# A change to a kernel

A Trainium2 kernel in raw Bass. Each change is traced through the code before it is run; then its result is given, and at the end why.

## The inputs

From the reference program:

~~~python
D_MODEL = 2048
BATCH = 1
SEQ = 256
DEPTH = 2
CHUNK = 64
N_MIXERS = 3
EPS = 1e-6
DA_HEAD_DIM = 128
DA_HEADS = D_MODEL // (2 * DA_HEAD_DIM)
DA_VALUE_DIM = 2 * DA_HEAD_DIM
Q_BLOCK = 128
S5_GROUP = 16
S5_GROUPS = D_MODEL // S5_GROUP
S5_STATE = 64
S5_DT_MIN = 0.001
S5_DT_MAX = 0.1
RET_QK_DIM = 256
RET_HEADS = D_MODEL // RET_QK_DIM
RET_V_DIM = 2 * RET_QK_DIM
ROPE_BASE = 10000.0
D_FF = 4 * D_MODEL
N_A = (DEPTH + N_MIXERS - 1) // N_MIXERS
N_B = (DEPTH + N_MIXERS - 2) // N_MIXERS
N_C = DEPTH // N_MIXERS
F32 = jnp.float32
DEPTH_2 = 1
FOX_HEAD_DIM = 128
FOX_WIDTH = D_MODEL // 2
FOX_HEADS = FOX_WIDTH // FOX_HEAD_DIM
RWKV_HEAD_DIM = 64
RWKV_WIDTH = D_MODEL // 2
RWKV_HEADS = RWKV_WIDTH // RWKV_HEAD_DIM
DECAY_LORA = max(32, int(round(D_MODEL ** 0.5 * 1.8 / 32)) * 32)
AAA_LORA = max(32, int(round(D_MODEL ** 0.5 * 1.8 / 32)) * 32)
RMS_EPS = 1e-6
GN_EPS = 64e-5
L2_EPS = 1e-12
FOX_COLS = sum(FOX_SIZES)
RWKV_COLS = sum(RWKV_SIZES)
def setup_inputs(seed=0):
    out = dict(first_inputs(seed))
    for name, value in second_inputs(seed + 1).items():
        if name != "x":
            out[name + "_2"] = value
    return out
def setup_inputs(seed=0):
    import zlib
    import numpy as np
    out = dict(_drawn_inputs(seed))
    spreads = {}
    factors = {'a_subln': 3.411,
     'b_a_re': 64.0,
     'b_a_im': 30.12,
     'b_log_dt': 36.576,
     'b_b_re': 41.192,
     'b_b_im': 44.288,
     'b_c_re': 42.984,
     'b_c_im': 45.912,
     'fox_forget_bias_2': 21.92,
     'rwkv_w2_2': 4.965,
     'rwkv_a0_2': 5.784,
     'rwkv_r_k_2': 3.746,
     'rwkv_ln_w_2': 4.389,
     'rwkv_ln_b_2': 8.0}
    for name, (base, spread) in spreads.items():
        noise = np.random.default_rng([zlib.crc32(name.encode()), seed]).standard_normal(out[name].shape)
        drawn = base * np.exp(spread * noise) if base else spread * noise
        out[name] = __import__('jax').numpy.asarray(drawn.astype(out[name].dtype))
    for name, factor in factors.items():
        out[name] = (out[name] * factor).astype(out[name].dtype)
    return out
~~~

## The kernel

This version passes the check below. Parts that the changes do not touch are left out, as marked.

~~~python
import math
from contextlib import ExitStack
import concourse.bass as bass
from concourse import mybir
F32 = mybir.dt.float32
F32R = mybir.dt.float32r
U16 = mybir.dt.uint16
ALU = mybir.AluOpType
ACT = mybir.ActivationFunctionType
AX = mybir.AxisListType.X
P = 128
S = 256
MT = S // P
D = 2048
KT = D // P
NW = 512
UK = 2
# ... lines 18 to 37 left out
F_SCALE = F_HD ** -0.5
R_HD = 64
R_HEADS = H1 // R_HD
R_PAIRS = R_HEADS // 2
LORA = 96
LC = F_HEADS + 2 * LORA
GN_EPS = 64e-5
L2_EPS = 1e-12
# ... lines 46 to 51 stand in the diff
S5_PAIRS = S5_GROUPS // 2
TWO_PI_A = 6.28125
TWO_PI_B = 8117.0 / 2 ** 22
TWO_PI_C = 2 * math.pi - TWO_PI_A - TWO_PI_B
ROUND = 1.5 * 2 ** 23
PI_BELOW = 3.1415925
S5_STEPS = 41
S5_PHASES = 35
# ... lines 60 to 85 left out
    def mark(self, sem, ins, *name):
        self.passed += 1
        assert self.value[name] == self.passed, (name, self.passed, self.value[name])
        ins.then_inc(sem, 1)
# ... lines 90 to 124 left out
        sums, turns, probs, scores = n >= 3, 2 <= n <= F_ITEMS + 1, 1 <= n <= F_ITEMS, n < F_ITEMS
# ... lines 126 to 133 left out
def rwkv_steps():
    pe, act, dve = [], [], [("one",)]
    for m in range(MT):
# ... lines 137 to 142 left out
        dve += [("kkh", m), ("rh", m), ("bh", m), ("kh", m), ("bt", m), ("kt", m)]
        dve += [("zz", i) for i in range(MT)] * (m == 0)
    ends = [[("mu", m), ("nm", m), ("yc", m), ("y2", m), ("vs", m), ("bv", m), ("sr", m), ("yn", m), ("yw", m),
# ... lines 146 to 148 left out
    for m in range(MT):
# ... lines 150 to 152 left out
        dve += [(name, m, k) for k in range(2) for name in ("gi", "x0", "xi")] + [("xt", m, k) for k in range(2)]
        for lv in range(1, LEVELS + 2):
            for k in range(2):
                pe += [("G", m, lv, k)] if lv <= LEVELS else []
                pe += [("H", m, lv, k)]
                dve += [("Q", m, lv, k, i) for i in range(2)] if lv <= LEVELS else []
                dve += early[lv] if m and k and lv in early else []
# ... lines 160 to 172 stand in the diff
    return pe, act, dve
def s5_steps():
    pe, act, dve, pool = [], [("p", 0)], [], []
    for k in range(S5_B + 5):
        turns, states = [("u0", k), ("u", k)] * (k < S5_B), [("g", k - 1)] * (1 <= k <= S5_B)
        pe += (states + turns if k < 4 else turns + states) + [("y", k - 4)] * (4 <= k < S5_B + 4)
        pe += [("h", (k - 6) // 2)] * (k >= 6 and k % 2 == 0)
# ... lines 180 to 203 left out
def build(nc, I, out):
    with ExitStack() as ctx:
# ... lines 206 to 214 left out
        def at(region, offset_kib, name, shape, dt=F32):
# ... lines 216 to 259 left out
        FW = at("mix", 16, "FW", [P, S5_HP, 2, 5 * S5_C])
# ... lines 261 to 299 left out
        kr = at("hid", 8, "kr", [P, MT, H1])
        vr = at("hid", 16, "vr", [P, MT, H1])
        zb = at("hid", 24, "zb", [P, MT, H1])
        kkrT = [at("mix", 16 * m, f"kkrT{m}", [P, R_PAIRS, 2, P]) for m in range(MT)]
# ... lines 304 to 313 left out
        bt = [at("mix", 36, "bt0", [P, H1]), at("gain", 4, "bt1", [P, H1])]
        par = at("gain", 0, "par", [P, H1])
        tmp = at("gain", 4, "tmp", [P, H1])
        A4 = [at("xt", 8 + 16 * e, f"A4{e}", [P, 8, 4, TC]) for e in range(2)]
# ... lines 318 to 321 left out
        nU = [at("mix", 32, "nU0", [P, H1]), at("hid", 0, "nU1", [P, H1])]
        nW = at("mix", 40, "nW", [P, H1])
        MM = at("mix", 44, "MM", [P, 2, R_PAIRS, R_HD])
        ST = at("gain", 0, "ST", [P, 2, R_PAIRS, R_HD])
        yy = [at("hid", 4, "yy0", [P, H1]), at("mix", 32, "yy1", [P, H1])]
# ... lines 327 to 353 left out
        lamT = sb("lamT", [P, MT, R_PAIRS, 2])
# ... lines 355 to 373 left out
        RPE, RACT, RDVE = Steps(rpe_names), Steps(ract_names), Steps(rdve_names)
# ... lines 375 to 405 left out
        acc = [[ctx.enter_context(nc.psum_tensor(f"acc{a}{m}", [P, NW], F32)) for m in range(MT)] for a in range(2)]
# ... lines 407 to 481 left out
        shift_mul = sem("shift_mul")
# ... lines 483 to 489 left out
        r_pe, r_act, r_dve = sem("r_pe"), sem("r_act"), sem("r_dve")
# ... lines 491 to 501 left out
        def _(sp):
# ... lines 503 to 524 left out
            def stream_mlp(w1, w2, lead, tail=None):
# ... lines 526 to 533 left out
                for b in range(FB):
# ... lines 535 to 541 left out
                    for v in range(4):
                        for p in range(UNITS):
# ... lines 544 to 548 left out
                            rows = w2[b * D + j * UK * P:b * D + (j + 1) * UK * P, c * NW:(c + 1) * NW]
# ... lines 550 to 593 left out
            for q in range(QT):
                cols = slice(q * NW, (q + 1) * NW)
                sp.dma_start(X[:, :, cols], I["x"][0].rearrange("(m p) n -> p m n", p=P)[:, :, cols]).then_inc(x_in[q], 16)
                if q:
                    sp.dma_start(gain[:, cols], I["norm_mix"][0:1, cols].broadcast_to([P, NW])).then_inc(gain_first[q], 16)
# ... lines 599 to 644 left out
            for j in range(UNITS):
                if j == 5:
                    turn_fox(2)
                rows = w[j * UK * P:(j + 1) * UK * P]
                sp.wait_ge(split_done, c0 * UNITS + j + 1)
                sp.dma_start(raw[:, j % RAW, :, 0:F_HEADS],
                             rows[:, 4 * H1:4 * H1 + F_HEADS].rearrange("(k p) n -> p k n", p=P)).then_inc(raw_in[j % RAW], 16)
                sp.dma_start(raw[:, j % RAW, :, F_HEADS:LC],
                             rows[:, 8 * H1 + F_HEADS:8 * H1 + LC].rearrange("(k p) n -> p k n", p=P)).then_inc(raw_in[j % RAW], 16)
# ... lines 654 to 673 left out
        def _(pool):
# ... lines 675 to 738 left out
            def s5_tables():
# ... lines 740 to 785 left out
                def squared():
                    nonlocal e0, flip
                    new = epow[:, flip]
                    flip = 1 - flip
                    ta, tb = ptmp[:, 0, 0:2 * S5_PAIRS].rearrange("p (c n) -> p c n", c=2), ptmp[:, 1, 0:S5_PAIRS]
# ... lines 791 to 801 left out
                for a in range(2):
                    for lvl in range(3):
                        w = 1 << lvl
                        sh = [P, 2, S5_PAIRS, w]
                        old, new = powr[:, a, :, :, 0:w], powr[:, a, :, :, w:2 * w]
                        by = [e0[:, c].unsqueeze(1).unsqueeze(3).broadcast_to(sh) for c in range(2)]
                        ta, tb = [ptmp[:, c, 0:2 * S5_PAIRS * w].rearrange("p (c n w) -> p c n w", c=2, w=w) for c in range(2)]
# ... lines 809 to 840 left out
                ta, tb = four(tmul[:, 0]), four(tmul[:, 1])
                for i in range(S5_PAIRS // 8):
                    b = i % 2
                    pairs = slice(8 * i, 8 * i + 8)
# ... lines 845 to 852 left out
                    pool.dma_start(r_dram[:, pairs], tmade[:, b]).then_inc(phases_out[b], 16)
                    g, e = i // S5_L, i % S5_L
                    rows = slice(64 * g + 16 * e, 64 * g + 16 * e + 16)
                    src = k_dram.rearrange("h q (a g c) n -> g c (h q a) n", a=4, g=2)[g][:, :, 0:(S5_L - e) * S5_C]
                    pool.dma_start(Tt[rows, :, e * S5_C:], src).then_inc(toep_in, 16)
                    if i == 5:
                        pool.dma_start(gain[:], norms[2].broadcast_to([P, D])).then_inc(gain_in, 16)
                for b in range(2):
                    pool.wait_ge(phases_out[b], 16 * 4)
                for q in range(QT):
                    h, cols = q // 2, slice((q % 2) * NW, (q % 2 + 1) * NW)
                    for m in range(MT):
                        pool.wait_ge(xn_done, MT * (QT * 2 + q) + m + 1)
                        rows = slice(64 * h + 32 * m, 64 * h + 32 * m + 32)
                        for e in range(S5_L):
                            pool.dma_start(U2[rows, e, cols], xn[e:P:S5_L, m, q * NW:(q + 1) * NW]).then_inc(u_in[q], 16)
# ... lines 869 to 940 left out
            def previous_tokens():
                for n in range(8):
# ... lines 943 to 947 left out
                    if n:
                        pool.dma_start(mixmu[:], I["rwkv_shift_mix_2"][:, n * NW:(n + 1) * NW].broadcast_to([P, NW])).then_inc(mixmu_in, 16)
            def delta_parameters():
                def bcast(name, dst, s):
                    pool.dma_start(dst, I[name].broadcast_to([P, H1])).then_inc(s, 16)
# ... lines 953 to 960 left out
                for m in range(MT):
                    if m:
                        pool.wait_ge(r_dve, RDVE["kt", m - 1])
                        bcast("rwkv_k_k_2", par[:], r_par_in)
                    pool.wait_ge(r_dve, RDVE["kk0", m])
                    bcast("rwkv_k_a_2", par[:], r_par_in)
                    pool.wait_ge(r_dve, RDVE["ka", m])
                    pool.dma_start(par[:], I["rwkv_r_k_2"].rearrange("o h n -> o (h n)").broadcast_to([P, H1])).then_inc(r_par_in, 16)
                pool.wait_ge(r_pe, RPE["L", 0])
                bcast("rwkv_ln_w_2", lnw[:], r_ln_in)
                bcast("rwkv_ln_b_2", lnb[:], r_ln_in)
            for n, g in enumerate(norms):
# ... lines 973 to 980 left out
                if n and n != 2:
                    pool.dma_start(gain[:], g.broadcast_to([P, D])).then_inc(gain_in, 16)
                if n == 4:
                    pool.dma_start(gain2[:], I["norm_gain_2"][0:1].broadcast_to([P, D])).then_inc(gain_in, 16)
# ... lines 985 to 997 left out
        def _(pe):
            t = Tally()
            def product(c, fill, par, aH, aL, mid=None, first=None, n=NW, between=None, slots=SLOTS):
                pe.wait_ge(acc_free, fill * 2 + 2)
                for j in range(UNITS):
# ... lines 1003 to 1009 left out
                    for u in range(UK):
                        k = j * UK + u
                        for m in range(MT):
                            rows, bank = slice(m * P, m * P + P), acc[par][m][:, 0:n]
# ... lines 1014 to 1016 left out
                    for u in range(UK):
                        k = j * UK + u
                        for m in range(MT):
                            rows, bank = slice(m * P, m * P + P), acc[par][m][:, 0:n]
# ... lines 1021 to 1060 left out
            def mlp(after=None, tail=False):
# ... lines 1062 to 1065 left out
                def paired(b, after, by_pe):
                    c, fill = b * 8 + (c0 + 4), b * 8 + (f0 + 4)
                    for p, (h, j) in enumerate(PAIRED):
# ... lines 1069 to 1077 left out
                        for u in range(UK):
                            k = j * UK + u
                            for m in range(MT):
                                rows, bank = slice(m * P, m * P + P), acc[h][m][:]
# ... lines 1082 to 1084 left out
                        for u in range(UK):
                            k = j * UK + u
                            for m in range(MT):
                                rows, bank = slice(m * P, m * P + P), acc[h][m][:]
# ... lines 1089 to 1321 left out
            def first_unit(j):
# ... lines 1323 to 1326 left out
                for u in range(UK):
                    k = GLU_FIRST[j] * UK + u
                    for m in range(MT):
                        rows = slice(m * P, m * P + P)
# ... lines 1331 to 1333 left out
                for u in range(UK):
                    k = GLU_FIRST[j] * UK + u
                    for m in range(MT):
                        rows = slice(m * P, m * P + P)
# ... lines 1338 to 1439 left out
            C = [tp[0], tp[1], wk[0], wk[1]]
            C = [b[:].rearrange("p a s -> p (a s)") for b in C]
            B = [acc[0][0], acc[0][1], acc[1][0], acc[1][1]]
            B = [b[:] for b in B] + C
            def wait(name_act=None, name_dve=None):
                if name_act:
                    pe.wait_ge(r_act, RACT[name_act])
                if name_dve:
                    pe.wait_ge(r_dve, RDVE[name_dve])
            def prep_lin(m):
                pe.wait_ge(r_low_in[m], 64)
                wait(name_dve=("one",))
                if m:
                    wait(("T", m - 1, 7))
# ... lines 1454 to 1459 left out
                RPE.mark(r_pe, last, "lin", m)
            def prep_cum(m):
                wait(name_dve=("sgL", m))
                wait(("siga", m))
# ... lines 1464 to 1469 left out
                RPE.mark(r_pe, last, "cum", m)
            def prep_tot(m):
                wait(("E3", m))
                for p in range(R_PAIRS):
                    last = nc.tensor.matmul(C[3][:, 2 * p:2 * p + 2], sg[m][:, p * P:p * P + P], tot[:], start=True, stop=True)
                RPE.mark(r_pe, last, "tot", m)
            def prep_turn(m, part):
                wait(("T", m, 3) if part else ("E3", m))
                pairs = ((kkh[m][:], "kkh"), (rr[:, m], "rh")) if part else ((E1[m][:], "bh"), (E2[m][:], "kh"))
                for i, (src, name) in enumerate(pairs):
                    wait(name_dve=(name, m))
                    for q in range(2):
                        if not part and i and q:
                            wait(("lam", m))
# ... lines 1484 to 1486 left out
                        RPE.mark(r_pe, last, "T", m, 4 * part + 2 * i + q)
# ... lines 1488 to 1508 left out
            pe.wait_ge(r_act, RACT["T", 1, 7])
# ... lines 1510 to 1512 left out
            half = [slice(0, TC), slice(TC, P)]
            quads = [(a, b) for a in range(2) for b in range(2)]
            heads = sorted(range(R_HEADS), key=lambda h: (h % 8, h))
            nat = lambda h: 2 * (h % 8) + h // 8
            head = lambda h: slice(nat(h) * R_HD, (nat(h) + 1) * R_HD)
            place = lambda p, c, lv: half[1 - c] if p % 2 and lv in (2, 4) else half[c]
            for m in range(MT):
                for j in range(4):
# ... lines 1521 to 1527 stand in the diff
                        pe.wait_ge(group_free, t.group + 6)
                    b0 = (0, 2, 6, 4)[j]
                    for pp in range(2):
                        for v in range(2):
                            for e, c in quads:
                                p = 2 * j + pp
                                o = B[b0 + e][half[c], (2 * pp + v) * P:(2 * pp + v + 1) * P]
                                last = nc.tensor.matmul(o, bkT[m][half[e], p, v, half[c]], kkrT[m][half[e], p, :, half[c]],
                                                        start=True, stop=True)
                    RPE.mark(r_pe, last, "A", m, j)
                wait(name_dve=("A", m, 1, 1))
                for p in range(R_PAIRS):
                    for e, c in quads:
                        last = nc.tensor.matmul(B[2 * e][half[c], p * TC:(p + 1) * TC], kkrT[m][half[e], p, 0, half[c]],
                                                bkT[m][half[e], p, 0, half[c]], start=True, stop=True)
                RPE.mark(r_pe, last, "L", m)
                wait(name_dve=("A", m, 3, 1))
                for h in range(R_HEADS):
                    for c in range(2):
                        last = nc.tensor.matmul(B[6 + h // 8][half[c], (h % 8) * TC:(h % 8 + 1) * TC], A4[h // 8][half[c], h % 8, 2],
                                                vr[half[c], m, head(h)], start=True, stop=True)
                RPE.mark(r_pe, last, "AV", m)
                for lv in range(LEVELS + 1):
                    q = QO[m] if lv % 2 else QE
                    for k in range(2):
                        if lv:
                            wait(("H", m, lv, k, 1), ("Q", m, lv, k, 1))
                        else:
                            wait(("AV", m, 1) if k else None, ("xi", m, k))
                        if lv < LEVELS:
                            for p in range(8):
                                cols = slice((p // 2) * TC, (p // 2 + 1) * TC)
                                for c in range(2):
                                    r = place(p, c, lv)
                                    g = XG[k][r, p, 1] if lv else A4[k][r, p, 0]
                                    last = nc.tensor.matmul(B[2 * k + p % 2][place(p, c, lv + 1), cols], g, q[r, 8 * k + p],
                                                            start=True, stop=True)
                            RPE.mark(r_pe, last, "G", m, lv + 1, k)
                        for p in range(8):
                            for c in range(2):
                                r = place(p, c, lv)
                                if 0 < lv < LEVELS - 1:
                                    x, cols = XG[k][r, p], slice((p // 2) * P, (p // 2 + 1) * P)
                                else:
                                    x, cols = XG[k][r, p, 0] if lv else A4[k][r, p, 0], slice((p // 2) * TC, (p // 2 + 1) * TC)
                                last = nc.tensor.matmul(B[4 + 2 * k + p % 2][place(p, c, lv + 1), cols], q[r, 8 * k + p], x,
# ... lines 1574 to 1639 stand in the diff
                pe.wait_ge(mix_done, 2 * c + 2)
                turn_stg(g0 + 2 * c, c % 2)
            for c in range(4):
                for j in range(UNITS):
                    par = j // HALF
                    if j % HALF == 0:
                        pe.wait_ge(acc_free, (f0 + 2 * c + par) * 2 + 2)
                        if par and c:
                            mixed_turn(c - 1)
                        elif par:
                            pe.wait_ge(r_dve, RDVE["ob", 1])
# ... lines 1651 to 1656 left out
                    for u in range(UK):
                        k = j * UK + u
                        for m in range(MT):
                            rows, bank = slice(m * P, m * P + P), acc[par][m][:]
                            nc.tensor.matmul(bank, xH[:, k, rows], wH[:, j % SPLIT, u], start=k % 8 == 0, stop=False)
                            nc.tensor.matmul(bank, xL[:, k, rows], wH[:, j % SPLIT, u], start=False, stop=False)
                    pe.wait_ge(split_done, (c0 + c) * UNITS + (j + 1 + RAW))
                    for u in range(UK):
                        k = j * UK + u
                        for m in range(MT):
                            rows, bank = slice(m * P, m * P + P), acc[par][m][:]
                            last = nc.tensor.matmul(bank, xH[:, k, rows], wL[:, j % SPLIT, u], start=False, stop=k % 8 == 7)
# ... lines 1669 to 1679 left out
            def last_high(j, m):
                for u in range(UK):
                    k, rows = j * UK + u, slice(m * P, m * P + P)
                    nc.tensor.matmul(acc[1][m][:], hH[:, k, rows], wH[:, j % SPLIT, u], start=k == 0, stop=False)
                    nc.tensor.matmul(acc[1][m][:], hL[:, k, rows], wH[:, j % SPLIT, u], start=False, stop=False)
            def last_low(j, m):
                for u in range(UK):
                    k, rows = j * UK + u, slice(m * P, m * P + P)
                    last = nc.tensor.matmul(acc[1][m][:], hH[:, k, rows], wL[:, j % SPLIT, u], start=False, stop=k == KT - 1)
# ... lines 1689 to 1707 left out
        def _(act):
            t = Tally()
            def split(c, half, small=False, units=None):
                for j in units or range(half * HALF, half * HALF + HALF):
# ... lines 1712 to 1715 left out
                    nc.scalar.copy(wH[:, j % SPLIT, :, 0:n], raw[:, j % RAW, :, 0:n]).then_inc(high_done, 1)
# ... lines 1717 to 1761 left out
            def high(n, nh, bank, dst):
                act.wait_ge(group_done, n + 1 - t.missed)
                nc.scalar.copy(dst, tp[bank][:]).then_inc(group_high, 1)
# ... lines 1765 to 1788 left out
            def lead_high(q):
                if q < QT - 1 and t.norm > 1:
                    act.wait_ge(lead_in[q], 16 * (LEADS.index(t.norm - 1) + 1))
                for g in (2 * q, 2 * q + 1):
                    if q < QT - 1 and t.norm > 1:
                        nc.scalar.copy(xH[:, 2 * g:2 * g + 2], xT[:, 2 * g:2 * g + 2]).then_inc(group_high, 1)
# ... lines 1795 to 1814 left out
            def mlp(after=None, ready=added, tail=False):
# ... lines 1816 to 1818 left out
                def block_of(b, after=None, entry=False, tail=False, by_pe=False):
# ... lines 1820 to 1822 left out
                    def turned(c):
                        act.wait_ge(turned_in[c], b * 16 + 16 * (n0 + 1))
                        for g in range(2):
                            two = slice(4 * c + 2 * g, 4 * c + 2 * g + 2)
                            nc.scalar.copy(hH[:, two], hT[:, two]).then_inc(group_high, 1)
                    def halves(c):
# ... lines 1829 to 1831 left out
                        for m in range(MT):
                            act.wait_ge(acc_free, b * 16 + (2 * (f0 + c) + 5 + m))
                            nc.scalar.copy(halved_rows[:, m], halves_of(stg[:, 0, m])).then_inc(halved_first, 1)
# ... lines 1835 to 1885 left out
            act.dma_start(lamv[:], I["a_lambda"].rearrange("o a d -> o (a d)").broadcast_to([P, 4 * DA_HD])).then_inc(lam_in, 16)
            act.dma_start(subg[:], I["a_subln"].broadcast_to([P, DA_VD])).then_inc(lam_in, 16)
# ... lines 1888 to 1904 left out
            def qk_turned(w, kind):
                for g in range(2):
# ... lines 1907 to 1909 left out
                    nc.scalar.copy(dst[:, k:k + 2], tp[g][:]).then_inc(group_free, 1)
# ... lines 1911 to 1929 left out
            def turned_probs(i):
# ... lines 1931 to 1934 left out
                nc.scalar.copy(pT[:, i % 2].rearrange("p k q -> p (k q)")[:, 0:nk], tp[i % 2][:, 0, 0:nk]).then_inc(group_free, 1)
# ... lines 1936 to 2034 left out
            nc.scalar.copy(rs4, tp[0][:, 0, 0:S5_L]).then_inc(rs_in, 1)
# ... lines 2036 to 2078 left out
            for k in range(S5_B + 5):
# ... lines 2080 to 2090 left out
                if k >= 6 and k % 2 == 0:
                    j = (k - 6) // 2
                    act.wait_ge(group_done, n0 + j + 1 - t.missed)
                    nc.scalar.copy(hH[:, j:j + 9:8], acc[1][1][:].rearrange("p (k s) -> p k s", k=2)).then_inc(group_high, 1)
# ... lines 2095 to 2127 left out
            act.dma_start(mixmu[:], I["rwkv_shift_mix_2"][:, 0:NW].broadcast_to([P, NW])).then_inc(f_in, 16)
            act.dma_start(lmu[:], I["rwkv_shift_mix_2"][:, 4 * H1:].broadcast_to([P, 2 * LORA])).then_inc(f_in, 16)
            act.dma_start(fbias[:], I["fox_forget_bias_2"].broadcast_to([P, F_HEADS])).then_inc(f_in, 16)
# ... lines 2131 to 2212 left out
            C = [tp[0], tp[1], wk[0], wk[1]]
            C = [b[:].rearrange("p a s -> p (a s)") for b in C]
            B = [acc[0][0], acc[0][1], acc[1][0], acc[1][1]]
            B = [b[:] for b in B] + C
            halves = [slice(0, NW), slice(NW, H1)]
            def factor(name, dst, bank, m):
                nc.scalar.activation(dst[:, halves[0]], C[bank], ACT.Exp, scale=NEG_DECAY)
                RACT.mark(r_act, nc.scalar.activation(dst[:, halves[1]], C[bank + 1], ACT.Exp, scale=NEG_DECAY), name, m)
            def prep_slot(p):
                if p == 2:
                    RACT.mark(r_act, nc.scalar.copy(decayR[:], decay[:]), "decay")
# ... lines 2224 to 2226 left out
                if s == 1:
                    act.wait_ge(r_pe, RPE["lin", m])
                    if m:
                        act.wait_ge(r_dve, RDVE["zz", 1])
                    nc.scalar.activation(sg[m][:, halves[0]], C[0], ACT.Sigmoid)
                    RACT.mark(r_act, nc.scalar.activation(sg[m][:, halves[1]], C[1], ACT.Sigmoid), "sigw", m)
                    act.wait_ge(r_act, RACT["sigw", m])
                    RACT.mark(r_act, nc.scalar.copy(sgH[m][:], sg[m][:]), "sgH", m)
                    nc.scalar.activation(sa[m][:, halves[0]], C[2], ACT.Sigmoid)
                    RACT.mark(r_act, nc.scalar.activation(sa[m][:, halves[1]], C[3], ACT.Sigmoid), "siga", m)
                    if m == 0:
                        act.wait_ge(shift_out, 17)
                        for i in range(MT):
                            RACT.mark(r_act, nc.scalar.activation(zs[:, i], zb[:, i], ACT.Sigmoid), "sz", i)
                if s == 2:
                    act.wait_ge(r_dve, RDVE["kks", m])
                    RACT.mark(r_act, nc.scalar.activation(rsm[:, 1], rsm[:, 0], ACT.Sqrt), "sqrt", m)
                if s == 3:
                    act.wait_ge(r_dve, RDVE["sum", m, 1])
                    RACT.mark(r_act, nc.scalar.activation(E2[m][:], E1[m][:], ACT.Exp, scale=-NEG_DECAY), "E2", m)
                    RACT.mark(r_act, nc.scalar.activation(E1[m][:], E1[m][:], ACT.Exp, scale=NEG_DECAY), "E1", m)
                    act.wait_ge(r_dve, RDVE["bon", m])
                    factor("E0", bt[m], 0, m)
                    factor("E3", par, 2, m)
                if s == 5:
                    act.wait_ge(r_pe, RPE["tot", m])
                    RACT.mark(r_act, nc.scalar.activation(lamT[:, m].rearrange("p a c -> p (a c)"), C[3][:, 0:2 * R_PAIRS], ACT.Exp), "lam", m)
                if s in (7, 9):
                    if s == 7:
                        act.wait_ge(r_dve, RDVE["bt", m])
                    for i in range(2 * s - 14, 2 * s - 10):
                        dst = (bkT if i < 4 else kkrT)[m][:, 4 * (i % 2):4 * (i % 2) + 4, (i // 2) % 2]
                        act.wait_ge(r_pe, RPE["T", m, i])
                        RACT.mark(r_act, nc.scalar.copy(dst, C[i % 4].rearrange("p (a t) -> p a t", a=4)), "T", m, i)
# ... lines 2261 to 2267 left out
            def end(m):
                act.wait_ge(r_dve, RDVE["vs", m])
                RACT.mark(r_act, nc.scalar.activation(rsm[:, 5], rsm[:, 4], ACT.Sqrt, bias=gn_eps, scale=1.0 / R_HD), "sd", m)
            for m in range(MT):
                act.wait_ge(r_pe, RPE["AV", m])
                for e in range(2):
                    RACT.mark(r_act, nc.scalar.copy(AV[:, 8 * e:8 * e + 8].rearrange("p a s -> p (a s)"), B[6 + e]), "AV", m, e)
                for lv in range(1, LEVELS + 2):
                    for k in range(2):
                        act.wait_ge(r_pe, RPE["H", m, lv, k])
                        for i in range(2):
                            x, b = XG[k].rearrange("p (a i) v t -> p a i v t", i=2)[:, :, i], B[4 + 2 * k + i]
                            if 1 < lv < LEVELS:
                                h = nc.scalar.copy(x.rearrange("p a v t -> p a (v t)"), b.rearrange("p (a w) -> p a w", a=4))
                            else:
                                h = nc.scalar.copy(x[:, :, 1 if lv == 1 else 0], b[:, 0:4 * TC].rearrange("p (a t) -> p a t", a=4))
                            RACT.mark(r_act, h, "H", m, lv, k, i)
                if m:
# ... lines 2286 to 2296 stand in the diff
            for b in range(2):
                act.wait_ge(gate_out[b], 64)
            def load_gates(c):
                if c == 1:
                    act.wait_ge(r_dve, RDVE["lz", 1])
                if c >= 2:
                    act.wait_ge(mix_done, 2 * (c - 1))
# ... lines 2304 to 2345 left out
        def _(dve):
            t = Tally()
            def split(c, half, small=False, units=None):
                for j in units or range(half * HALF, half * HALF + HALF):
# ... lines 2350 to 2564 left out
            def own(*name):
                dve.wait_ge(d_dve, DDVE[name])
# ... lines 2567 to 2661 left out
            def factors():
                dve.wait_ge(s5_act, 4)
                sn, cs, mag = sv[:, 6], sv[:, 10], sv[:, 5]
# ... lines 2665 to 2699 left out
            def phases():
                dve.wait_ge(s5_turn, 1)
                for g in range(2):
                    half = slice(64 * g, 64 * g + 64)
                    src = wk[0][half].rearrange("p a s -> p (a s)")[:, 0:3 * P].rearrange("p (v s g) -> p v s g", v=3, g=2)
                    nc.vector.tensor_copy(srs[half], src[:, :, :, g]).then_inc(s5_back, 1)
            def turned_matrices(b, dst, sign):
                for g in range(2):
                    half = slice(64 * g, 64 * g + 64)
# ... lines 2709 to 2727 left out
            def powers(h, j):
# ... lines 2729 to 2736 left out
                old, new = [[FW[:, :, r, S5_C * i:S5_C * i + S5_C] for r in range(2)] for i in (j, j + 1)]
# ... lines 2738 to 2915 left out
            def shift_mix(n):
# ... lines 2917 to 2923 left out
                nc.vector.tensor_tensor(o, prev[:], stg[:, c % 2], ALU.subtract).then_inc(shift_mul, 1)
                dve.wait_ge(shift_mul, 2 * n + 1)
                if n:
                    dve.wait_ge(mixmu_in, 16 * n)
                nc.vector.tensor_tensor(o, o, mu, ALU.mult).then_inc(shift_mul, 1)
                dve.wait_ge(shift_mul, 2 * n + 2)
# ... lines 2930 to 2977 left out
            C = [tp[0], tp[1], wk[0], wk[1]]
            C = [b[:].rearrange("p a s -> p (a s)") for b in C]
            B = [acc[0][0], acc[0][1], acc[1][0], acc[1][1]]
            B = [b[:] for b in B] + C
# ... lines 2982 to 2984 left out
            eight = lambda b: b.rearrange("p (a t) -> p a t", a=8)
            TT = nc.vector.tensor_tensor
            def step(ins, *name):
                RDVE.mark(r_dve, ins, *name)
            def own(*name):
                dve.wait_ge(r_dve, RDVE[name])
            def normed_keys(m):
                if m:
                    dve.wait_ge(r_pe, RPE["T", m - 1, 7])
                kk = kkh[m]
                dve.wait_ge(r_par_in, 16 * (3 * m + 1))
                step(TT(kk[:], kr[:, m], par[:], ALU.mult), "kk0", m)
# ... lines 2997 to 3000 left out
            def decays_low(m):
                dve.wait_ge(r_act, RACT["sgH", m])
                step(TT(sgL[m][:], sg[m][:], sgH[m][:].bitcast(F32), ALU.subtract), "sgL", m)
            def keys_scaled(m):
                kk = kkh[m]
                dve.wait_ge(r_act, RACT["sqrt", m])
# ... lines 3007 to 3011 left out
            def keys_mixed(m):
                dve.wait_ge(r_act, RACT["siga", m])
# ... lines 3014 to 3016 left out
                step(nc.vector.scalar_tensor_tensor(kr[:, m], tmp[:], 1.0, kr[:, m], ALU.add, ALU.mult), "k'", m)
# ... lines 3018 to 3020 left out
            def running(m):
                dve.wait_ge(r_pe, RPE["cum", m])
# ... lines 3023 to 3025 left out
            def bonus(m):
                own("k'", m)
                step(TT(tmp[:], rr[:, m], kr[:, m], ALU.mult), "bo0", m)
# ... lines 3029 to 3033 left out
            def decayed(m):
                dve.wait_ge(r_act, RACT["E3", m])
                step(TT(kkh[m][:], kkh[m][:], bt[m][:], ALU.mult), "kkh", m)
# ... lines 3037 to 3039 left out
            def prep_slot(p):
# ... lines 3041 to 3043 left out
                if p == 10:
                    for i in range(MT):
                        dve.wait_ge(r_act, RACT["sz", i])
# ... lines 3047 to 3061 left out
                if s == 5:
                    own("bh", m)
                    step(TT(E2[m][:], kr[:, m], E2[m][:], ALU.mult), "kh", m)
                if s == 6:
                    own("kkh", m)
                    step(TT(bt[m][:], sa[m][:], par[:], ALU.mult), "bt", m)
                    step(TT(kr[:, m], kr[:, m], par[:], ALU.mult), "kt", m)
            slot_chunks(prep_slot, lambda k: None)
            def low_half(k0, parts=range(4)):
# ... lines 3071 to 3077 stand in the diff
                step(nc.vector.tensor_reduce(rsm[:, 3], hd(y[:]), AX, ALU.add), "mu", m)
                own("mu", m)
                step(nc.vector.tensor_scalar(rsm[:, 3], rsm[:, 3], -1.0 / R_HD, None, ALU.mult), "nm", m)
            def end_centre(m):
                y = yy[m]
                own("nm", m)
                step(TT(hd(y[:]), hd(y[:]), wide(rsm[:, 3]), ALU.add), "yc", m)
            def end_square(m):
                y = yy[m]
# ... lines 3087 to 3091 left out
            def end_gated(m):
                y = yy[m]
                own("vs", m)
                step(TT(hd(y2[:]), hd(vr[:, m]), wide(rsm[:, 8 + m]), ALU.mult), "bv", m)
                dve.wait_ge(r_act, RACT["sd", m])
                step(nc.vector.reciprocal(rsm[:, 7], rsm[:, 5]), "sr", m)
                own("sr", m)
                step(TT(hd(y[:]), hd(y[:]), wide(rsm[:, 7]), ALU.mult), "yn", m)
                dve.wait_ge(r_ln_in, 32)
                own("yn", m)
                step(TT(y[:], y[:], lnw[:], ALU.mult), "yw", m)
                own("yw", m)
                step(TT(y[:], y[:], lnb[:], ALU.add), "yb", m)
                own("yb", m)
# ... lines 3106 to 3115 stand in the diff
            def end_last():
                y = yy[1]
                dve.wait_ge(r_act, RACT["sd", 1])
                step(nc.vector.reciprocal(rsm[:, 7], rsm[:, 5]), "sr", 1)
                own("sr", 1)
                step(TT(hd(y[:]), hd(y[:]), wide(rsm[:, 7]), ALU.mult), "yn", 1)
                own("yn", 1)
                step(TT(y[:], y[:], zb[:, 1], ALU.mult), "yw", 1)
# ... lines 3124 to 3126 left out
            for m in range(MT):
                for j in range(4):
# ... lines 3129 to 3132 left out
                    dve.wait_ge(r_pe, RPE["A", m, j])
                    b0 = (0, 2, 6, 4)[j]
                    for e in range(2):
                        dst = A4[e][:, 2 * j:2 * j + 2].rearrange("p a (v w) t -> p (a v) w t", v=2)
                        step(TT(dst, B[b0 + e].rearrange("p (a w t) -> p a w t", a=4, w=2),
                                mask2[:, :, 0:TC].unsqueeze(1).broadcast_to([P, 4, 2, TC]), ALU.mult), "A", m, j, e)
                dve.wait_ge(r_pe, RPE["L", m])
# ... lines 3140 to 3142 left out
                for k in range(2):
                    h8 = slice(8 * k, 8 * k + 8)
                    own("A", m, 3, k)
                    step(TT(A4[k][:, :, 0], A4[k][:, :, 0], over(eye64[:]), ALU.add), "gi", m, k)
                    step(TT(QE[:, h8], eight(B[2 * k]), over(level[:, 0, 0:TC]), ALU.mult), "x0", m, k)
                    own("x0", m, k)
                    step(TT(QE[:, h8], QE[:, h8], over(eye64[:]), ALU.add), "xi", m, k)
                for k in range(2):
                    own("gi", m, k)
                    step(TT(XG[k][:, :, 0], A4[k][:, :, 0], over(level[:, 1, 0:TC]), ALU.mult), "xt", m, k)
                for lv in range(1, LEVELS + 1):
                    for k in range(2):
                        q = (QO[m] if lv % 2 else QE)[:, 8 * k:8 * k + 8].rearrange("p (a i) t -> p a i t", i=2)
                        by = level[:, lv + 1, 0:TC].unsqueeze(1).broadcast_to([P, 4, TC])
                        dve.wait_ge(r_pe, RPE["G", m, lv, k])
                        for i in range(2):
                            g = B[2 * k + i][:, 0:4 * TC].rearrange("p (a t) -> p a t", a=4)
                            step(TT(q[:, :, i], g, by, ALU.mult), "Q", m, lv, k, i)
                        if m and k and lv > 1:
# ... lines 3162 to 3193 stand in the diff
            end_sums(1)
            end_last()
            low_half(8, range(2))
            split(t.chunk, 1, units=(4,))
            low_half(8, range(2, 4))
            t.high += 4
            t.group += 4
            c0, f0, h0 = t.chunk, t.fill, t.high
# ... lines 3202 to 3274 left out
~~~

## The check

Each version is built for the chip and then run in the instruction-level simulator with its race detector on. The run must end, and the outputs must be finite and agree with the reference within bounds. A version can fail by a data race, a semaphore race, a deadlock, NaN or inf, wrong values, a read of memory that it has not written, or a refusal by the build. The simulator fills memory that was never written with NaN and refuses most reads of bytes that still belong to an earlier tile.

## Change 1, to the kernel above

~~~diff
--- before.py
+++ after.py
@@ -46,6 +46,8 @@
 NEG_DECAY = -math.exp(-0.5)
 TC = 64
 LEVELS = 5
+ENTERED = [(1,), (0, 1)]
+MOVED = [1, 0]
 S5_C = 16
 S5_P = 64
 S5_GROUPS = D // S5_C
@@ -160,13 +162,13 @@
                 act += [("H", m, lv, k, i) for i in range(2)]
         if m:
             dve += ends[0][5:]
-        pe += [("U", m), ("W", m), ("M", m), ("R", m), ("N", m), ("Y", m), ("S", m, 0), ("O", m, 0), ("S", m, 1), ("O", m, 1)]
+        pe += [("U", m), ("W", m), ("M", m), ("R", m)]
+        pe += [("N", 1), ("S", 1), ("Y", 1)] if m else [("N0", 0), ("Y", 0), ("N", 0), ("S", 0)]
+        pe += [("O", m, c) for c in ENTERED[m]]
         act += [("sd", 0)] * m + [(name, m, q) for name in "UW" for q in range(2)]
-        act += [(name, m, q) for name in "MY" for q in range(2)]
-        dve += [("R", m, c) for c in range(2)]
-        dve += [("bv", 1), ("tb", 1), ("tz", 1), ("lz", 1)] * m
-        for c in range(2):
-            dve += [("sl", m, c), ("sn", m, c), ("S", m, c)]
+        act += [("M", m)] + [("Y", m, q) for q in range(2)]
+        dve += [("sl", 1)] * m + [("R", m, c) for c in ENTERED[m]]
+        dve += [("bv", 1), ("tb", 1), ("sn", 1), ("S", 1), ("tz", 1), ("lz", 1)] if m else [("N0", 0), ("sl", 0), ("sn", 0), ("S", 0)]
         dve += [("O", m, e) for e in range(2)]
     act += [("sd", 1)]
     dve += ends[1]
@@ -1521,7 +1523,8 @@
                     if m:
                         if j == 2:
                             wait(("Y", m - 1, 1))
-                        wait(name_dve=("O", m - 1, 1) if j == 3 else ("S", m - 1, 1))
+                        if j in (1, 3):
+                            wait(name_dve=("O", m - 1, 1) if j == 3 else ("S", m - 1))
                     elif j == 2:
                         turn_half(fo, range(2, 4))
                     elif j == 3:
@@ -1574,66 +1577,71 @@
                                                         start=True, stop=True)
                         RPE.mark(r_pe, last, "H", m, lv + 1, k)
                 wait(("H", m, LEVELS + 1, 1, 1))
+                moved = MOVED[m]
+                pairs = [(p, e, slice(p * P + 64 * e, p * P + 64 * e + 64)) for p in range(R_PAIRS) for e in range(2)]
+                def passed_on(c):
+                    for i in range(0, len(pairs), 2):
+                        for p, e, cols in pairs[i:i + 2]:
+                            nc.tensor.matmul(B[2 + c][half[e], p * TC:(p + 1) * TC], kr[half[c], m, cols], vr[half[c], m, cols],
+                                             start=True, stop=False)
+                        for p, e, cols in pairs[i:i + 2]:
+                            last = nc.tensor.matmul(B[2 + c][half[e], p * TC:(p + 1) * TC], bt[m][half[c], cols], nW[half[c], cols],
+                                                    start=False, stop=True)
+                    return last
+                def taken_along():
+                    for p, e, cols in pairs:
+                        last = nc.tensor.matmul(B[moved][half[e], p * TC:(p + 1) * TC], MM[half[e], moved, p], ST[half[e], moved, p],
+                                                start=True, stop=True)
+                    RPE.mark(r_pe, last, "S", m)
+                def within():
+                    for h in heads:
+                        cols = slice((nat(h) % 8) * TC, (nat(h) % 8 + 1) * TC)
+                        for c in range(2):
+                            nc.tensor.matmul(B[6 + nat(h) // 8][half[c], cols], A4[h // 8][half[c], h % 8, 1], nW[half[c], head(h)],
+                                             start=True, stop=False)
+                        for c in range(2):
+                            last = nc.tensor.matmul(B[6 + nat(h) // 8][half[c], cols], A4[h // 8][half[c], h % 8, 3],
+                                                    vr[half[c], m, head(h)], start=False, stop=True)
+                    RPE.mark(r_pe, last, "Y", m)
                 for name, b0 in (("U", 0), ("W", 2)):
                     for h in heads:
-                        for c in range(2):
+                        for c in ENTERED[m] if name == "U" else range(2):
                             src = kkh[m][half[c], head(h)] if name == "U" else AV[half[c], h]
                             last = nc.tensor.matmul(B[b0 + nat(h) // 8][half[c], (nat(h) % 8) * TC:(nat(h) % 8 + 1) * TC],
                                                     XG[h // 8][half[c], h % 8, 0], src, start=True, stop=True)
                     RPE.mark(r_pe, last, name, m)
                 wait(("U", m, 1))
-                for p in range(R_PAIRS):
-                    for c, e in quads:
-                        cols = slice(p * P + 64 * e, p * P + 64 * e + 64)
-                        last = nc.tensor.matmul(B[c][half[e], p * TC:(p + 1) * TC], nU[m][half[c], cols], bt[m][half[c], cols],
-                                                start=True, stop=True)
+                for p, e, cols in pairs:
+                    last = nc.tensor.matmul(B[moved][half[e], p * TC:(p + 1) * TC], nU[m][half[moved], cols], bt[m][half[moved], cols],
+                                            start=True, stop=True)
                 RPE.mark(r_pe, last, "M", m)
-                for p in range(R_PAIRS):
-                    for c, e in quads:
-                        cols = slice(p * P + 64 * e, p * P + 64 * e + 64)
+                for p, e, cols in pairs:
+                    for c in ENTERED[m]:
                         last = nc.tensor.matmul(B[4 + c][half[e], p * TC:(p + 1) * TC], nU[m][half[c], cols], A4[e][half[c], p, 1],
                                                 start=True, stop=True)
                 RPE.mark(r_pe, last, "R", m)
                 wait(("W", m, 1))
-                for p in range(R_PAIRS):
-                    for c, e in quads:
-                        cols = slice(p * P + 64 * e, p * P + 64 * e + 64)
-                        nc.tensor.matmul(B[2 + c][half[e], p * TC:(p + 1) * TC], kr[half[c], m, cols], vr[half[c], m, cols],
-                                         start=True, stop=False)
-                    for c, e in quads:
-                        cols = slice(p * P + 64 * e, p * P + 64 * e + 64)
-                        last = nc.tensor.matmul(B[2 + c][half[e], p * TC:(p + 1) * TC], bt[m][half[c], cols], nW[half[c], cols],
-                                                start=False, stop=True)
-                RPE.mark(r_pe, last, "N", m)
-                for h in heads:
-                    cols = slice((nat(h) % 8) * TC, (nat(h) % 8 + 1) * TC)
-                    for c in range(2):
-                        nc.tensor.matmul(B[6 + nat(h) // 8][half[c], cols], A4[h // 8][half[c], h % 8, 1], nW[half[c], head(h)],
-                                         start=True, stop=False)
-                    for c in range(2):
-                        last = nc.tensor.matmul(B[6 + nat(h) // 8][half[c], cols], A4[h // 8][half[c], h % 8, 3], vr[half[c], m, head(h)],
-                                                start=False, stop=True)
-                RPE.mark(r_pe, last, "Y", m)
-                for c in range(2):
-                    if c == 0:
-                        wait(("M", m, 1))
-                        if m:
-                            wait(name_dve=("S", m - 1, 1))
-                    else:
-                        wait(name_dve=("S", m, 0))
-                    for p in range(R_PAIRS):
-                        for e in range(2):
-                            last = nc.tensor.matmul(B[c][half[e], p * TC:(p + 1) * TC], MM[half[e], c, p], ST[half[e], c, p],
-                                                    start=True, stop=True)
-                    RPE.mark(r_pe, last, "S", m, c)
-                    wait(name_dve=("R", m, 1))
-                    for p in range(R_PAIRS):
-                        for e in range(2):
-                            last = nc.tensor.matmul(B[4 + e][half[c], p * TC:(p + 1) * TC], kkrT[m][half[e], p, 1, half[c]], ST[half[e], c, p],
-                                                    start=True, stop=True)
+                if m:
+                    RPE.mark(r_pe, passed_on(0), "N", 1)
+                    wait(("M", 1), ("S", 0))
+                    taken_along()
+                    within()
+                else:
+                    RPE.mark(r_pe, passed_on(0), "N0", 0)
+                    within()
+                    RPE.mark(r_pe, passed_on(1), "N", 0)
+                    wait(("M", 0), ("N0", 0))
+                    taken_along()
+                wait(name_dve=("R", m, 1))
+                for c in ENTERED[m]:
+                    if m and c:
+                        wait(name_dve=("S", 1))
+                    for p, e, cols in pairs:
+                        last = nc.tensor.matmul(B[4 + e][half[c], p * TC:(p + 1) * TC], kkrT[m][half[e], p, 1, half[c]], ST[half[e], c, p],
+                                                start=True, stop=True)
                     RPE.mark(r_pe, last, "O", m, c)
             t.group += 4
-            pe.wait_ge(r_dve, RDVE["S", 1, 1])
+            pe.wait_ge(r_dve, RDVE["S", 1])
             pe.wait_ge(group_free, t.group + 2)
             c0, f0, g0 = t.chunk, t.fill, t.group + 4
             def mixed_turn(c):
@@ -2286,11 +2294,11 @@
                     end(m - 1)
                 for name, dst, b0 in (("U", nU[m], 0), ("W", nW, 2)):
                     act.wait_ge(r_pe, RPE[name, m])
+                    rows = slice(TC, P) if name == "U" and m == 0 else slice(0, P)
                     for q in range(2):
-                        RACT.mark(r_act, nc.scalar.mul(dst[:, q * NW:(q + 1) * NW], B[b0 + q], -1.0), name, m, q)
+                        RACT.mark(r_act, nc.scalar.mul(dst[rows, q * NW:(q + 1) * NW], B[b0 + q][rows], -1.0), name, m, q)
                 act.wait_ge(r_pe, RPE["M", m])
-                for c in range(2):
-                    RACT.mark(r_act, nc.scalar.copy(MM[:, c].rearrange("p a s -> p (a s)"), B[c]), "M", m, c)
+                RACT.mark(r_act, nc.scalar.copy(MM[:, MOVED[m]].rearrange("p a s -> p (a s)"), B[MOVED[m]]), "M", m)
                 act.wait_ge(r_pe, RPE["Y", m])
                 for q in range(2):
                     RACT.mark(r_act, nc.scalar.copy(yy[m][:, q * NW:(q + 1) * NW], B[6 + q]), "Y", m, q)
@@ -3071,7 +3079,6 @@
                 for g in parts:
                     low(t.high + g, g % 2, xH[:, k0 + 2 * g:k0 + 2 * g + 2], xL[:, k0 + 2 * g:k0 + 2 * g + 2])
             own("kt", 1)
-            nc.vector.memset(ST[:, 0], 0.0).then_inc(shift_mul, 1)
             def end_mean(m):
                 y = yy[m]
                 own("O", m, 1)
@@ -3106,10 +3113,11 @@
                 step(TT(y[:], y[:], y2[:], ALU.add), "yv", m)
                 own("yv", m)
                 step(TT(zb[:, m], zb[:, m], y[:], ALU.mult), "ob", m)
-            def gate_ahead():
+            def bias_ahead():
                 step(TT(hd(y2[:]), hd(vr[:, 1]), wide(rsm[:, 9]), ALU.mult), "bv", 1)
                 own("bv", 1)
                 step(TT(y2[:], y2[:], lnb[:], ALU.add), "tb", 1)
+            def gate_ahead():
                 own("tb", 1)
                 step(TT(y2[:], y2[:], zb[:, 1], ALU.mult), "tz", 1)
                 step(TT(zb[:, 1], zb[:, 1], lnw[:], ALU.mult), "lz", 1)
@@ -3162,32 +3170,38 @@
                             (end_mean, end_centre, end_square, end_sums)[lv - 2](0)
                 if m:
                     end_gated(0)
+                    dve.wait_ge(r_pe, RPE["O", 0, 1])
+                    step(TT(ST[:, 1], ST[:, 0], lamT[:, 1, :, 0:1].broadcast_to([P, R_PAIRS, R_HD]), ALU.mult), "sl", 1)
                 dve.wait_ge(r_pe, RPE["R", m])
-                for c in range(2):
+                for c in ENTERED[m]:
                     dst = kkrT[m][:, :, 1, c * TC:(c + 1) * TC]
                     step(TT(dst, dst, eight(B[4 + c]), ALU.add), "R", m, c)
                 if m:
+                    bias_ahead()
+                    dve.wait_ge(r_pe, RPE["N", 1])
+                    own("sl", 1)
+                    step(TT(ST[:, 1], ST[:, 1], eight(B[2]), ALU.add), "sn", 1)
+                    dve.wait_ge(r_pe, RPE["S", 1])
+                    own("sn", 1)
+                    step(TT(ST[:, 1], ST[:, 1], eight(B[0]), ALU.add), "S", 1)
                     gate_ahead()
-                for c in range(2):
-                    new = ST[:, 1 - c]
-                    if c:
-                        own("S", m, 0)
-                    if c or m:
-                        dve.wait_ge(r_pe, RPE["O", m, 0] if c else RPE["O", m - 1, 1])
-                    else:
-                        dve.wait_ge(shift_mul, 17)
-                    step(TT(new, ST[:, c], lamT[:, m, :, c:c + 1].broadcast_to([P, R_PAIRS, R_HD]), ALU.mult), "sl", m, c)
-                    dve.wait_ge(r_pe, RPE["N", m])
-                    own("sl", m, c)
-                    step(TT(new, new, eight(B[2 + c]), ALU.add), "sn", m, c)
-                    dve.wait_ge(r_pe, RPE["S", m, c])
-                    own("sn", m, c)
-                    step(TT(new, new, eight(B[c]), ALU.add), "S", m, c)
+                else:
+                    dve.wait_ge(r_pe, RPE["N0", 0])
+                    step(nc.vector.tensor_copy(ST[:, 1], eight(B[2])), "N0", 0)
+                    own("N0", 0)
+                    step(TT(ST[:, 0], ST[:, 1], lamT[:, 0, :, 1:2].broadcast_to([P, R_PAIRS, R_HD]), ALU.mult), "sl", 0)
+                    dve.wait_ge(r_pe, RPE["N", 0])
+                    own("sl", 0)
+                    step(TT(ST[:, 0], ST[:, 0], eight(B[3]), ALU.add), "sn", 0)
+                    dve.wait_ge(r_pe, RPE["S", 0])
+                    own("sn", 0)
+                    step(TT(ST[:, 0], ST[:, 0], eight(B[1]), ALU.add), "S", 0)
                 dve.wait_ge(r_pe, RPE["O", m, 1])
                 dve.wait_ge(r_act, RACT["Y", m, 1])
+                rows = slice(0, P) if m else slice(TC, P)
                 for e in range(2):
-                    dst = yy[m][:].rearrange("p (a e s) -> p a e s", e=2, s=R_HD)[:, :, e]
-                    step(TT(dst, dst, eight(B[4 + e]), ALU.add), "O", m, e)
+                    dst = yy[m][rows].rearrange("p (a e s) -> p a e s", e=2, s=R_HD)[:, :, e]
+                    step(TT(dst, dst, eight(B[4 + e][rows]), ALU.add), "O", m, e)
             end_mean(1)
             end_centre(1)
             end_square(1)
~~~

### Trace

1. The hunks, in order.
 - Constants: `ENTERED = [(1,), (0, 1)]`, `MOVED = [1, 0]`.
 - `rwkv_steps`: new order and names for PE (`N0`, `N`, `Y`, `S`, `O`), ACT (one `M`) and DVE (`N0`, `sl`, `sn`, `S`).
 - PE `A` prologue: for m=1 the DVE wait stays only at j=1 and j=3.
 - PE tail: U, M and R restricted by chunk; N, S and Y reordered; banks B[0] to B[7] are touched.
 - ACT: U copies rows 64:128 at m=0; one M copy.
 - DVE: the `memset` of `ST[:, 0]` and its `shift_mul` increment go; `gate_ahead` is split; the state chain is rewritten; O adds rows 64:128 at m=0.

2. Do the step lists match the code?
 - PE m=0: U, W, M, R, N0, Y, N, S, O(0,1). The code calls `passed_on(0)`, `within()`, `passed_on(1)`, `taken_along()`, then O for c=1. PE m=1: N, S, Y, O(1,0), O(1,1), matching the other branch.
 - DVE m=0: R(0,1), N0, sl, sn, S, O, O. DVE m=1: sl, R, R, bv, tb, sn, S, tz, lz, O, O, with `bias_ahead` before sn and `gate_ahead` after S.
 - ACT: U, W, M, Y. The assertion in `mark` holds for the printed lines.

3. Is the arithmetic kept? The old state before chunk (0,0) was zero, so U, M and R for that chunk multiplied zero. Now `ST[:, 1]` is the copy of B[2], `ST[:, 0]` is lam[1]·ST1 + B[3] + B[1], and at m=1 `ST[:, 1]` is lam[0]·ST0 + B[2] + B[0]. The state after the last chunk has no printed use. The recurrence is unchanged.

4. Is something unwritten read? At m=0 `nU[0]` has rows 64:128 only, and M reads `nU[m][half[moved], cols]` with moved=1 while R uses c=1 only. `MM[:, 0]` is first read at m=1, after ACT M(1). O(0,1) fills rows 64:128 of B[4] and B[5], and DVE adds `eight(B[4 + e][rows])` with those rows. `ST[:, 1]` is written by N0 before PE reads it, by `wait(("M", 0), ("N0", 0))`. Each such read has its writer.

5. The removed `memset` overlaid `par` (both at gain 0, 4 KiB). The first ST write is now N0, still behind the kept `own("kt", 1)`. The matching `dve.wait_ge(shift_mul, 17)` is also removed; `shift_mix` needs at most 2·7+2 = 16. No printed wait needs the lost increment.

6. Accumulation in `passed_on`: for each p, two starts, e=0 on partitions 0:64 and e=1 on 64:128, then two accumulating matmuls. The Trainium skill's PSUM page says a starting matmul clears written bits over the bank and the quadrants that it writes. The two halves are different quadrants, and one p closes before the next opens, so no partial sum is lost.

7. The ST hazards across m. `sl` of m=1 writes `ST[:, 1]`, which PE read in S(0) and O(0,1); `dve.wait_ge(r_pe, RPE["O", 0, 1])` orders it. It reads `ST[:, 0]` from DVE S(0); `own("O", m, 1)` in `end_mean(0)` stands between and has a higher count. PE O(1,1) waits `("S", 1)`. These are ordered.

8. Banks inside m=0. M writes B[1] after ACT U was waited for. `passed_on` writes B[2] and B[3] after `wait(("W", m, 1))`. `taken_along` overwrites B[1] after ACT M. O writes B[4] and B[5] after R(0,1) and the earlier H copies. Nothing collides here.

9. Now the m=1 prologue, with b0 = (0, 2, 6, 4)[j].
 - j=0 writes B[0], B[1]; j=1 writes B[2], B[3]; j=2 writes B[6], B[7]; j=3 writes B[4], B[5].
 - The old line waited on `("S", m - 1, 1)` at j = 0, 1 and 2. The new test `if j in (1, 3):` gives j=0 no wait at all.
 - Who last reads B[0] and B[1] in m=0? B[0] held U, and ACT U was waited for before M. B[1] got `taken_along` with moved=1, and DVE reads it in `step(TT(ST[:, 0], ST[:, 0], eight(B[1]), ALU.add), "S", 0)`.

10. Does another line order that read before the j=0 writes?
 - PE after S(0): `wait(name_dve=("R", m, 1))`, O(0,1) into B[4] and B[5] (16 matmuls), mark, then m=1, j=0. For m=0, `if m and c:` is false, so O has no S wait.
 - R(0,1) comes before N0, sl, sn and S on DVE, so its count says nothing about S(0). The highest DVE count PE has seen is N0, also before S(0).
 - The ACT waits seen by PE (M, W, U) do not depend on DVE S(0).
 - A(1,0) itself waits for nothing: its loop issues matmuls on `bkT[1]` and `kkrT[1]`, ready since prep.
 - The first wait that covers S(0) is at j=1, after all of j=0's matmuls have been issued.

11. The consequence. DVE can start S(0) only once PE marks S(0). From then PE runs O and then the e=1 matmuls of A(1,0) into B[1], with starts, while DVE reads all of B[1] after also finishing sl and sn. The PSUM page states that a TensorE write and a VectorE read of the same bank and quadrant are not arbitrated and raise a collision; the engines run independently unless a semaphore joins them. This is both a write-after-read race on the bytes and a bank conflict.

12. The other prologue waits. j=1 has S(0), which covers the sn read of B[3] and the N0 read of B[2]. j=2 waits ACT Y(0,1) for B[6] and B[7], with S(0) already seen. j=3 waits DVE O(0,1). The remaining slots are guarded; j=0 alone is not.

13. Could a deadlock come first? PE's N0, M and R waits all point to work fed by earlier PE marks, and DVE's sl(1) waits O(0,1), which PE reaches without DVE S(0). No cycle appears. The forecast is a data race on B[1] between DVE S(0) and PE A(1,0), with no happens-before edge on any schedule; wrong values in `ST[:, 0]` would be secondary.

Verdict before the run: it fails with a data race (chance of passing: 5 in 100).

### Result

The version failed with a data race.

~~~text
PsumBankConflict: PSUM bank conflict (core 0): PE WRITE(acc01) and the earlier PE WRITE(acc01) both use PSUM bank 1, partitions 0-31, and nothing orders them: the earlier instruction is PE instruction #12996 and engine PE is only synchronized with PE instructions through #12885. PSUM collision: two Tensor Engine matmuls from different row tiles (stationary operands at SBUF partitions 0 and 64, tiling mode 64x64) write the same PSUM bank quadrant (partitions 0-63 and 0-63) without ordering. The PE array runs different row tiles of one tiling mode concurrently; on trn2 this is NRT error 1004 (PSUM_COLLISION) at 4 or more fp32 columns per matmul and silently wrong sums at 1-2 columns.
Prior Instruction I-18248 :  PE Matmult out=[dt.float32@acc01_set+448:[[512, 64], [1, 64]]] in=[dt.float32@ST_158_set+960:[[1024, 64], [1, 64]], dt.float32@MM_157_set+960:[[1024, 64], [1, 64]]] start_tensor_calc=True stop_tensor_calc=True tile_size=(64, 64) tile_position=(0, 0) 
Current Instruction I-18269 :  PE Matmult out=[dt.float32@acc01_set:[[512, 64], [1, 128]]] in=[dt.float32@kkrT1_122_set+131072:[[2048, 64], [128, 2], [1, 64]], dt.float32@bkT1_124_set+131072:[[2048, 64], [1, 64]]] start_tensor_calc=True stop_tensor_calc=True tile_size=(64, 64) tile_position=(64, 0) 
~~~

## Trying a fix

Steps 9 to 11 find the unguarded `j == 0`. The message shows its PE side: acc01 is `B[1]`; prior #12996 is `taken_along` from partition 0, current I-18269 is `A` from 64, PE synchronized through #12885. DVE `("S", 0)` must precede `j == 0`; it also covers `j == 1`.

~~~diff
--- before.py
+++ after.py
@@ -1524,5 +1524,5 @@
                         if j == 2:
                             wait(("Y", m - 1, 1))
-                        if j in (1, 3):
+                        if j in (0, 3):
                             wait(name_dve=("O", m - 1, 1) if j == 3 else ("S", m - 1))
                     elif j == 2:
~~~

DVE marks `("S", 0)` after PE marks `S` and after reading `B[1]`, so waiting at `j == 0` orders both accesses before `A`. Queue order carries that to `j == 1`, whose `N0` and `sn` reads precede `S` on DVE. No count or space changes, and `S` needs no later PE work, so no cycle appears. The remaining risk is a fault hidden later, in the reordered m=1 tail or the following product; its printed waits look complete. Chance of passing: 88 in 100.

The patched version passed the check.

The pass confirms that the wait at `j == 0`, with queue order for `j == 1`, closes both `B[1]` pairs in the simulator; the patched version was not run on a chip. It cures the fault and keeps the change's dropped wait at `j == 2`. It gives up the overlap of `A` at j=0 with DVE `S`. The cause's "must precede `j == 0`" is too wide: the e=0 writes go to `B[0]`.

## Why change 1 failed

The deciding rule is on the Trainium skill's PSUM page: TensorE writes from different row tiles of one tiling mode into one PSUM bank and quadrant must not be in flight together, and software has to order them. TensorE queue order is not enough. Before the change, the DVE wait on `("S", m - 1, 1)` at j=0 protected these lines.

A chip would be exposed too: nothing stops A(1,0) from overwriting `B[1]` while DVE reads it. Whether the two PE writes would overlap there, with 16 `O` matmuls between them, was not tried on a chip.

The trace in hindsight. The forecast was right. Steps 9 and 10 decided it, and both hold.

The trace is incomplete, though: steps 11 and 13 pair A(1,0) with the DVE read, while the message pairs it with PE's own S(0) matmul in another row tile. The row-tile rule was not applied to `B[1]`. Both pairs come from the same missing wait.

The patched version's pass supports the closings of steps 3 to 8 in the simulator only. For step 12, the `S` wait now stands at j=0 and reaches j=1 by queue order; the waits at j=2 and j=3 are unchanged.

To carry over. When a wait before reusing PSUM banks is narrowed to some loop trips, list for each trip the last reader of its banks and, for each quadrant of them, the last TensorE writer from each row tile and tiling mode. TensorE program order alone does not keep writes from two row tiles of one tiling mode apart in one bank and quadrant. Writes to different quadrants of a bank, such as those of `within()`, do not collide.
